# A change to a kernel

A Trainium2 kernel in Tile. Each change is traced through the code before it is run; then its result is given, and at the end why.

## The inputs

From the reference program:

~~~python
D_MODEL = 2048
BATCH = 1
SEQ = 256
DEPTH = 2
NORM_EPS = 1e-6
MIX_WIDTH = D_MODEL
CONV_CH = MIX_WIDTH // 2
CONV_K = 3
GLA_HEADS = 4
GLA_DV = (MIX_WIDTH // 2) // GLA_HEADS
GLA_DK = GLA_DV // 2
GLA_GATE_RANK = 16
GLA_GATE_TEMP = 16.0
GLA_CHUNK = 64
ATTN_HEADS = 16
ATTN_HEAD_DIM = D_MODEL // ATTN_HEADS
DILATED_GROUPS = ((128, 1), (512, 4), (2048, 16))
ATTN_BLOCK = 128
D_FF = 4 * D_MODEL
N_EVEN = (DEPTH + 1) // 2
N_ODD = DEPTH // 2
IN_SIZES = (CONV_CH, CONV_CH, CONV_CH, GLA_HEADS * GLA_DK, GLA_HEADS * GLA_DK,
            GLA_HEADS * GLA_DV, GLA_HEADS * GLA_DV, GLA_GATE_RANK)
IN_OFFSETS = tuple(int(v) for v in np.cumsum(IN_SIZES)[:-1])
IN_COLS = sum(IN_SIZES)
kernel_name = "hybrid_conv_gla_dilated_trunk"
_first_inputs = setup_inputs
_narrow_inputs = setup_inputs
~~~

The reference program's inputs, by name, type and shape:

~~~text
x: float32 [1, 256, 2048]
norm_mix_g: float32 [2, 2048]
norm_mlp_g: float32 [2, 2048]
final_norm_g: float32 [2048]
hyb_w_in: float32 [1, 2048, 6160]
conv_w: float32 [1, 3, 1024]
gla_w_gate2: float32 [1, 16, 512]
gla_b_gate: float32 [1, 512]
gla_norm_g: float32 [1, 256]
hyb_w_out: float32 [1, 2048, 2048]
attn_w_qkv: float32 [1, 2048, 6144]
attn_w_o: float32 [1, 2048, 2048]
mlp_w1: float32 [2, 2048, 8192]
mlp_w2: float32 [2, 8192, 2048]
~~~

## The kernel

This version passes the check below.

~~~python
import math
from collections import deque
from contextlib import ExitStack
import numpy as np
import concourse.bass as bass
import concourse.tile as tile
from concourse import mybir
from concourse._compat import with_exitstack
F32 = mybir.dt.float32
F32R = mybir.dt.float32r
U8 = mybir.dt.uint8
AF = mybir.ActivationFunctionType
OP = mybir.AluOpType
AX = mybir.AxisListType
P = 128
T = 256
D = 2048
NK = D // P
HEADS = 16
DH = 128
GH = 4
DK = 128
DV = 256
CONV = 1024
DFF = 8192
NCHUNK = 4
EPS = 1e-6
C_MIX0, C_MLP0, C_MIX1, C_MLP1, C_FIN = 0, 16, 32, 48, 64
C_CONV = 80
C_GLA = 104
N_VEC = 106
class Group:
    def __init__(self, src, first, n, kind, rhs, evac, korder=None):
        self.src, self.first, self.n, self.kind = src, first, n, kind
        self.rhs, self.evac, self.korder = rhs, evac, korder
        self.ps = {}
@with_exitstack
def trunk_kernel(ctx: ExitStack, tc, xin, vecs, w_in, w_gate, w_gate2, w_out, w_qkv, w_o, w1, w2, w2f,
                 cmat, dlmat, masks, out):
    nc = tc.nc
    pe, dve, act, pool = nc.tensor, nc.vector, nc.scalar, nc.gpsimd
    PSUM = bass.MemoryType.PSUM
    small = ctx.enter_context(tc.tile_pool(name="small", bufs=1))
    const = ctx.enter_context(tc.tile_pool(name="const", bufs=1))
    wts = ctx.enter_context(tc.tile_pool(name="wts", bufs=1))
    tmp = ctx.enter_context(tc.tile_pool(name="tmp", bufs=2))
    psum = ctx.enter_context(tc.tile_pool(name="psum", bufs=8, space=PSUM))
    ctx.enter_context(tc.manual_schedule())
    RAW, WB, LA, WARM = 4, 5, 4, 5
    def bank(name):
        return psum.tile([P, 512], F32, tag="ps", name=name)
    vec = small.tile([P, N_VEC], F32, name="vec")
    cm = small.tile([P, 2, P], F32, name="cm")
    ident, cums = cm[:, 0, :], cm[:, 1, :]
    ones = small.tile([P, 1], F32, name="ones")
    small.tile([P, 88], F32, name="fill")
    wts.tile([P, 16], F32, name="fill2")
    x = const.tile([P, NK, T], F32, name="x")
    gpool = tc.alloc_tile_pool(name="gla", bufs=1)
    msk = gpool.tile([P, 8, P], U8, name="msk")
    wg2 = gpool.tile([P, 512], F32, name="wg2")
    ap_ = {}
    def end_gla():
        while bg:
            advance()
        gpool.release()
        ap_["p"] = ctx.enter_context(tc.tile_pool(name="att", bufs=2, reuse_waits="tile"))
        ap_["dl"] = ap_["p"].tile([P, 2, 384], F32, bufs=1, name="dl")
        act.dma_start(ap_["dl"], dlmat)
    act.dma_start(vec, vecs)
    dve.memset(ones, 1.0)
    act.activation(tmp.tile([P, 8], F32, tag="rv", name="first")[:, :1], ones, AF.Copy)
    busy = tmp.tile([P, T], F32, tag="sqp", bufs=1, name="busy")
    pool.memset(busy, 0.0)
    p = bank("warm")
    for _ in range(WARM):
        pe.matmul(p[:, :T], lhsT=busy[:, :P], rhs=busy, start=True, stop=True)
    steps = []
    def add(g):
        for i in range(g.n):
            steps.append((g, i))
    raws, his, los = {}, {}, {}
    def parts(s):
        return (slice(0, 512), slice(512, 1024)) if s == 0 else (slice(0, 1024),)
    def load(s):
        g, i = steps[s]
        raws[s] = wts.tile([P, 1024], F32, tag="raw", bufs=RAW, name=f"raw{s}")
        for c in parts(s):
            nc.sync.dma_start(raws[s][:, c], g.src[g.first + i, :, c])
    def split_high(s):
        his[s] = wts.tile([P, 1024], F32R, tag="wh", bufs=WB, name=f"wh{s}")
        for c in parts(s):
            act.activation(his[s][:, c], raws[s][:, c], AF.Copy)
    def split_low(s):
        r = raws.pop(s)
        los[s] = wts.tile([P, 1024], F32R, tag="wl", bufs=WB, name=f"wl{s}")
        for c in parts(s):
            dve.tensor_tensor(los[s][:, c], r[:, c], his[s][:, c].bitcast(F32), op=OP.subtract)
    def mm(out_, lhsT, rhs, start, stop):
        pe.matmul(out_, lhsT=lhsT, rhs=rhs, start=start, stop=stop, skip_group_check=True)
    def three(p, wh, wl, rhs, start, stop):
        hi, lo = rhs[:, :T], rhs[:, T:]
        mm(p, wh, hi, start, False)
        mm(p, wh, lo, False, False)
        mm(p, wl, hi, False, stop)
    def part_of(g, j):
        return g.ps[j // 2][:, (j % 2) * T:(j % 2 + 1) * T]
    def sub_a(g, i, j, wh, wl):
        if j // 2 not in g.ps:
            g.ps[j // 2] = bank(f"acc{j // 2}")
        p = part_of(g, j)
        for kk in range(2):
            n = 2 * i + kk
            c = slice(kk * 512 + j * P, kk * 512 + (j + 1) * P)
            three(p, wh[:, c], wl[:, c], g.rhs(n), n == 0 and j % 2 == 0, n == 15)
    def sub_b(g, i, j, wh, wl):
        tt, kk = divmod(j, 2)
        if tt not in g.ps:
            g.ps[tt] = bank(f"accv{tt}")
        p = g.ps[tt]
        n = 2 * i + kk
        a = g.rhs(n)
        hi, lo = a[:, tt * P:(tt + 1) * P], a[:, T + tt * P:T + (tt + 1) * P]
        c = slice(kk * 512, (kk + 1) * 512)
        mm(p, hi, wh[:, c], n == 0, False)
        mm(p, lo, wh[:, c], False, False)
        mm(p, hi, wl[:, c], False, n == 15)
    def sub_g(g, i, j, wh, wl):
        if 0 not in g.ps:
            g.ps[0] = bank("accg")
        p = g.ps[0]
        for kk in range(2 * j, 2 * j + 2):
            n = 8 * i + kk
            c = slice(kk * P, (kk + 1) * P)
            three(p[:, :T], wh[:, c], wl[:, c], g.rhs(n), n == 0, n == 15)
    bg = []
    clock = [0]
    def advance():
        clock[0] += 1
        for item in bg:
            if item[1] <= clock[0]:
                wait = next(item[0], None)
                if wait is None:
                    bg.remove(item)
                else:
                    item[1] = clock[0] + wait
                return
    def spawn(gen, after=1):
        bg.append([gen, clock[0] + after])
    xs = {}
    def scale_split(k, col):
        t = const.tile([P, 2 * T], F32R, tag=f"xs{k}", name=f"xs{k}")
        g_ = vec[:, col + k:col + k + 1]
        act.activation(t[:, :T], x[:, k, :], AF.Copy, scale=g_)
        dve.scalar_tensor_tensor(t[:, T:], x[:, k, :], g_, t[:, :T].bitcast(F32),
                                 op0=OP.mult, op1=OP.subtract)
        xs[k] = t
    ssq = {}
    def square_sum(k, first=0):
        if k == first:
            ssq["a"] = const.tile([P, T], F32, tag="ssq", bufs=2, name="ssq")
            act.activation(ssq["a"], x[:, k, :], AF.Square)
            ssq["all"] = [ssq["a"]]
        else:
            sq = tmp.tile([P, T], F32, tag="sq", name="sq")
            act.activation(sq, x[:, k, :], AF.Square)
            dve.tensor_tensor(ssq["a"], ssq["a"], sq, op=OP.add)
    def square_sum_pool(k):
        if k == 0:
            ssq["p"] = const.tile([P, T], F32, tag="ssq", bufs=2, name="ssqp")
            pool.tensor_tensor(ssq["p"], x[:, k, :], x[:, k, :], op=OP.mult)
        else:
            sq = tmp.tile([P, T], F32, tag="sqp", bufs=1, name="sqp")
            pool.tensor_tensor(sq, x[:, k, :], x[:, k, :], op=OP.mult)
            pool.tensor_tensor(ssq["p"], ssq["p"], sq, op=OP.add)
    R = {}
    def rsqrt_cols(dst, src, scale, n):
        v = tmp.tile([P, 8], F32, tag="rv", name="rv")[:, :n]
        a = tmp.tile([P, 8], F32, tag="ra", name="ra")[:, :n]
        dve.tensor_scalar(v, src, scale, EPS, op0=OP.mult, op1=OP.add)
        act.activation(a, v, AF.Sqrt)
        dve.reciprocal(dst, a)
        dve.tensor_tensor(a, dst, dst, op=OP.mult)
        dve.tensor_tensor(a, a, v, op=OP.mult)
        dve.tensor_scalar(a, a, -0.5, 1.5, op0=OP.mult, op1=OP.add)
        dve.tensor_tensor(dst, dst, a, op=OP.mult)
    def norm_factor(last=False):
        p = bank("pss")
        for tt in range(2):
            for a in ssq["all"]:
                mm(p[:, tt:tt + 1], a[:, tt * P:(tt + 1) * P], ones, a is ssq["all"][0],
                   a is ssq["all"][-1])
        yield 1
        c = R["c"] = small.tile([P, 2], F32, tag="rc", bufs=2, name="rc")
        rsqrt_cols(c, p[:, :2], 1.0 / D, 2)
        yield 7
        p = bank("prb")
        for tt in range(2):
            pe.matmul(p[:, tt * P:(tt + 1) * P], lhsT=c[:, tt:tt + 1].to_broadcast([P, P]),
                      rhs=ident, start=True, stop=True)
        R["ps"] = p
        if last:
            return
        yield 1
        b = R["b"] = const.tile([P, T], F32, tag="rb", bufs=2, name="rb")
        act.activation(b, p[:, :T], AF.Copy)
        b2 = R["b2"] = const.tile([P, T], F32, tag="rb2", bufs=2, name="rb2")
        dve.tensor_tensor(b2, b, b, op=OP.mult)
        yield 1
    def grab(p, tag="u", bufs=4):
        u = tmp.tile([P, T], F32, tag=tag, bufs=bufs, name=tag)
        act.activation(u, p, AF.Copy)
        return u
    def split_into(t, v):
        act.activation(t[:, :T], v, AF.Copy)
        dve.tensor_tensor(t[:, T:], v, t[:, :T].bitcast(F32), op=OP.subtract)
    later = deque()
    def flush():
        while later:
            later.popleft()()
    def residual(k, p, col=None, last=False, mlp=False):
        if mlp:
            t = tmp.tile([P, T], F32, tag="t", bufs=3, name="t")
            dve.tensor_tensor(t, p, R["b2"], op=OP.mult)
            p = t
        dve.tensor_tensor(x[:, k, :], x[:, k, :], p, op=OP.add)
        if col is not None:
            def rest():
                if last:
                    if k == 0:
                        fp = ctx.enter_context(
                            tc.tile_pool(name="fin", bufs=1, reuse_waits="tile"))
                        xf["x"] = fp.tile([P, NK, T], F32, name="xf")
                    if k == NK - 1:
                        sq = tmp.tile([P, T], F32, tag="sq", name="sq")
                        act.activation(sq, x[:, k, :], AF.Square)
                        ssq["all"].append(sq)
                    else:
                        square_sum(k)
                    act.activation(xf["x"][:, k, :], x[:, k, :], AF.Copy,
                                   scale=vec[:, col + k:col + k + 1])
                else:
                    scale_split(k, col)
                    square_sum(k)
                if k == NK - 1 and not last:
                    spawn(norm_factor(), 15)
            later.append(rest)
    ys = {}
    def y_tile(k):
        ys[k] = const.tile([P, 2 * T], F32R, tag=f"ys{k}", name=f"ys{k}")
        return ys[k]
    gl = {"ended": 0}
    def evac_qk(pair):
        def f(j, p):
            if j == 0:
                gl["q", pair] = gpool.tile([P, 2, T], F32, tag="gq", bufs=2, name="gq")
                gl["k", pair] = gpool.tile([P, 2, T], F32, tag="gk", bufs=2, name="gk")
            u = grab(p) if pair == 0 else p
            def rest():
                if j < 2:
                    dve.scalar_tensor_tensor(gl["q", pair][:, j, :], u, DK ** -0.5, R["b"],
                                             op0=OP.mult, op1=OP.mult)
                else:
                    dve.tensor_tensor(gl["k", pair][:, j - 2, :], u, R["b"], op=OP.mult)
            if pair == 0:
                spawn(after_norm(rest))
            else:
                rest()
        return f
    def after_norm(f):
        while "b" not in R:
            yield 1
        f()
        yield 1
    def evac_v(store, i):
        def f(tt, p):
            if tt == 0:
                store[i] = (ap_["p"] if ap_ else gpool).tile([P, 2, 512], F32, tag="v", bufs=2, name="v")
            act.activation(store[i][:, tt, :], p, AF.Copy, scale=R["c"][:, tt:tt + 1])
        return f
    def evac_glow(j, p):
        t = grab(p, "sq", 2)
        ga = gl["ga"] = gpool.tile([32, T], F32, tag="ga", bufs=1, name="ga")
        dve.memset(ga, 1.0)
        def rest():
            dve.tensor_tensor(ga[:16, :], t[:16, :], R["b"][:16, :], op=OP.mult)
            spawn(gates(), 12)
        spawn(after_norm(rest), 2)
    def gates():
        la = gl["la"] = gpool.tile([P, 2, 512], F32, tag="la", bufs=1, name="la")
        ps = [bank("pz") for _ in range(2)]
        for tt in range(2):
            pe.matmul(ps[tt], lhsT=gl["ga"][:17, tt * P:(tt + 1) * P], rhs=wg2[:17, :],
                      start=True, stop=True)
        yield 3
        for tt in range(2):
            act.activation(la[:, tt, :], ps[tt], AF.Abs)
        act.activation(la, la, AF.Exp, scale=-1.0)
        act.activation(la, la, AF.Ln, bias=1.0)
        yield 1
        for tt in range(2):
            dve.scalar_tensor_tensor(la[:, tt, :], ps[tt], 0.0, la[:, tt, :], op0=OP.min,
                                     op1=OP.subtract)
        yield 1
    def gla_pair(pair):
        while gl["ended"] < pair:
            yield 1
        q, k = gl["q", pair], gl["k", pair]
        la = gl["la"]
        p = bank("pg")
        for h in range(2):
            for tt in range(2):
                c = (2 * pair + h) * P
                pe.matmul(p[:, h * T + tt * P:h * T + (tt + 1) * P], lhsT=la[:, tt, c:c + P],
                          rhs=cums, start=True, stop=True)
        yield 2
        G = gpool.tile([P, 2, T], F32, tag="G", name="G")
        act.activation(G.rearrange("p h t -> p (h t)"), p, AF.Copy)
        yield 2
        gs = gpool.tile([P, 2, 1], F32, tag="gs", name="gs")
        dve.tensor_tensor(gs, G[:, :, 63:64], G[:, :, 127:128], op=OP.add)
        AT = gpool.tile([P, 4, P], F32, tag="AT", name="AT")
        dve.memset(AT, 0.0)
        off = gpool.tile([P, 2, P], F32, tag="off", name="off")
        E, W, PS = {}, {}, {}
        def halves(t, b):
            v = t.rearrange("p h (n s b) -> p (h n) s b", s=2, b=b)
            return v[:, :, 0, :], v[:, :, 1, :]
        def expo(lv):
            b = 1 << lv
            e = E[lv] = gpool.tile([P, 2, T], F32, tag="E", bufs=2, name="E")
            if b <= 64:
                g0, g1 = halves(G, b)
                e0, e1 = halves(e, b)
                mid = g0[:, :, b - 1:b].to_broadcast([P, T // b, b])
                dve.tensor_tensor(e0, mid, g0, op=OP.subtract)
                if b < 64:
                    dve.tensor_tensor(e1, g1, mid, op=OP.subtract)
                else:
                    dve.tensor_copy(e1, g1)
        def exp(lv):
            e = E[lv]
            if lv < 7:
                act.activation(e, e, AF.Exp)
                return
            act.activation(e[:, :, 128:192], G[:, :, 128:192], AF.Exp)
            for h in range(2):
                g_, e_ = G[:, h, :], e[:, h, :]
                act.activation(e_[:, :64], g_[:, :64], AF.Exp, scale=-1.0, bias=gs[:, h, :])
                act.activation(e_[:, 64:128], g_[:, 64:128], AF.Exp, scale=-1.0,
                               bias=g_[:, 127:128])
                act.activation(e_[:, 192:], g_[:, 192:], AF.Exp, bias=g_[:, 191:192])
        def weigh(lv):
            b = 1 << lv
            w = W[lv] = gpool.tile([P, 2, T], F32, tag="W", bufs=2, name="W")
            e = E.pop(lv)
            for s, src in ((0, k), (1, q)):
                dve.tensor_tensor(halves(w, b)[s], halves(e, b)[s], halves(src, b)[s], op=OP.mult)
        def score(lv):
            p = PS[lv] = bank("psc")
            for h in range(2):
                if lv == 7:
                    w = W[lv]
                    pe.matmul(p[:, h * P:(h + 1) * P], lhsT=w[:, h, :P], rhs=w[:, h, P:],
                              start=True, stop=True)
                else:
                    for tt in range(2):
                        c = slice(tt * P, (tt + 1) * P)
                        l, r = (k, q) if lv < 0 else (W[lv], W[lv])
                        pe.matmul(p[:, (2 * h + tt) * P:(2 * h + tt + 1) * P], lhsT=l[:, h, c],
                                  rhs=r[:, h, c], start=True, stop=True)
        def merge(lv):
            p = PS.pop(lv)
            W.pop(lv, None)
            if lv == 7:
                act.activation(off.rearrange("p h t -> p (h t)"), p[:, :T], AF.Copy)
            else:
                m = msk[:, lv + 1, :].unsqueeze(1).to_broadcast([P, 4, P])
                dve.copy_predicated(AT, m, p.rearrange("p (b t) -> p b t", b=4))
        for st in range(9):
            if st < 8:
                expo(st)
                yield 2
                exp(st)
            yield 2 if st < 8 else 6
            score(st - 1)
            yield 1
            if st < 8:
                weigh(st)
            yield 2
            merge(st - 1)
            yield 1
        if pair == 0:
            r = gl["r"].rearrange("p n t -> p (n t)")
            act.activation(r, r, AF.Silu)
        yield 3
        v = gl["v"][pair]
        for h in range(2):
            po = bank("po")
            for dvt in range(2):
                c = slice(h * DV + dvt * P, h * DV + (dvt + 1) * P)
                o_ = po[:, dvt * T:(dvt + 1) * T]
                mm(o_[:, :P], v[:, 0, c], AT[:, 2 * h, :], True, True)
                mm(o_[:, P:], v[:, 0, c], off[:, h, :], True, False)
                mm(o_[:, P:], v[:, 1, c], AT[:, 2 * h + 1, :], False, True)
                yield 1
            sq = gpool.tile([P, 2, T], F32, tag="E", bufs=2, name="osq")
            act.activation(sq.rearrange("p d t -> p (d t)"), po, AF.Square)
            yield 4
            pss = bank("pos")
            for tt in range(2):
                for dvt in range(2):
                    mm(pss[:, tt:tt + 1], sq[:, dvt, tt * P:(tt + 1) * P], ones, dvt == 0,
                       dvt == 1)
            yield 1
            rc = tmp.tile([P, 2], F32, tag="orc", name="orc")
            rsqrt_cols(rc, pss[:, :2], 1.0 / DV, 2)
            yield 8
            prb = bank("porb")
            for tt in range(2):
                pe.matmul(prb[:, tt * P:(tt + 1) * P], lhsT=rc[:, tt:tt + 1].to_broadcast([P, P]),
                          rhs=ident, start=True, stop=True)
            yield 2
            rb = gpool.tile([P, T], F32, tag="orb", bufs=1, name="orb")
            act.activation(rb, prb[:, :T], AF.Copy)
            y = gpool.tile([P, 2, T], F32, tag="W", bufs=2, name="oy")
            for dvt in range(2):
                n = (2 * pair + h) * 2 + dvt
                dve.scalar_tensor_tensor(y[:, dvt, :], po[:, dvt * T:(dvt + 1) * T],
                                         vec[:, C_GLA + dvt:C_GLA + dvt + 1], rb,
                                         op0=OP.mult, op1=OP.mult)
                dve.tensor_tensor(y[:, dvt, :], y[:, dvt, :], gl["r"][:, n, :], op=OP.mult)
                split_into(y_tile(8 + n), y[:, dvt, :])
                yield 1
        gl["ended"] += 1
    def evac_r(half):
        def f(j, p):
            u = grab(p)
            n = 4 * half + j
            def rest():
                if n == 0:
                    gl["r"] = gpool.tile([P, 8, T], F32, name="r")
                pool.tensor_tensor(gl["r"][:, n, :], u, R["b"], op=OP.mult)
            later.append(rest)
        return f
    cv = {}
    def evac_conv(which, half):
        def f(j, p):
            n = 4 * half + j
            if which == "c":
                u = cv[n] = gpool.tile([P, T], F32, tag=f"cc{j}", bufs=1, name=f"cc{j}")
                act.activation(u, p, AF.Copy)
                return
            u = grab(p)
            def rest_x():
                pool.tensor_tensor(u, u, cv[n], op=OP.mult)
                pool.tensor_tensor(u, u, R["b2"], op=OP.mult)
                y = cv[n]
                w = [vec[:, C_CONV + i * 8 + n:C_CONV + i * 8 + n + 1] for i in range(3)]
                yield 3 + 2 * j
                act.activation(y, u, AF.Copy, scale=w[2])
                yield 3
                for s in (1, 2):
                    dve.scalar_tensor_tensor(y[:, s:], u[:, :T - s], w[2 - s], y[:, s:],
                                             op0=OP.mult, op1=OP.add)
            def rest_b():
                pool.tensor_tensor(u, u, R["b"], op=OP.mult)
                pool.tensor_tensor(u, u, cv[n], op=OP.mult)
                yield 4 + 2 * j
                split_into(y_tile(n), u)
            spawn(rest_x() if which == "x" else rest_b())
        return f
    at = {}
    def evac_aqk(pair):
        def f(j, p):
            if j == 0:
                at["q", pair] = ap_["p"].tile([P, 2, T], F32, tag="gq", name="aq")
                at["k", pair] = ap_["p"].tile([P, 2, T], F32, tag="gk", name="ak")
            dst = at["q" if j < 2 else "k", pair][:, j % 2, :]
            dve.tensor_tensor(dst, p, R["b"], op=OP.mult)
            if j == 3:
                (spawn(head(2 * pair), 4), spawn(head(2 * pair + 1), 5))
        return f
    def head(h):
        q, k = at["q", h // 2][:, h % 2, :], at["k", h // 2][:, h % 2, :]
        v = at["v"][h // 4]
        vc = slice((h % 4) * DH, (h % 4 + 1) * DH)
        slope = 2.0 ** (-8.0 * (h + 1) / HEADS)
        bias = ap_["p"].tile([P, 384], F32, tag="bias", name="bias")
        dve.scalar_tensor_tensor(bias, ap_["dl"][:, 0, :], slope, ap_["dl"][:, 1, :], op0=OP.mult, op1=OP.add)
        ps = bank("pqk")
        pe.matmul(ps[:, :P], lhsT=q[:, :P], rhs=k[:, :P], start=True, stop=True)
        pe.matmul(ps[:, P:384], lhsT=q[:, P:], rhs=k, start=True, stop=True)
        yield 1
        st = ap_["p"].tile([P, 3, P], F32, tag="st", name="st")
        sf = st.rearrange("p b t -> p (b t)")
        dve.scalar_tensor_tensor(sf, ps[:, :384], DH ** -0.5, bias, op0=OP.mult, op1=OP.add)
        nm = ap_["p"].tile([P, 3], F32, tag="nm", name="nm")
        dve.tensor_reduce(nm, st, axis=AX.X, op=OP.max, negate=True)
        dve.tensor_tensor(nm[:, 1:2], nm[:, 1:2], nm[:, 2:3], op=OP.min)
        z = ap_["p"].tile([P, 2], F32, tag="z", name="z")
        act.activation(sf[:, :P], sf[:, :P], AF.Exp, bias=nm[:, 0:1], accum_out=z[:, 0:1])
        act.activation(sf[:, P:], sf[:, P:], AF.Exp, bias=nm[:, 1:2], accum_out=z[:, 1:2])
        yield 2
        dve.reciprocal(z, z)
        dve.tensor_scalar(sf[:, :P], sf[:, :P], z[:, 0:1], None, op0=OP.mult)
        dve.tensor_scalar(sf[:, P:], sf[:, P:], z[:, 1:2], None, op0=OP.mult)
        yield 9
        pt = bank("ppt")
        for b in range(3):
            pe.transpose(pt[:, b * P:(b + 1) * P], st[:, b, :], ident)
        yield 1
        pT = ap_["p"].tile([P, 384], F32, tag="pT", name="pT")
        act.activation(pT, pt[:, :384], AF.Copy)
        yield 3
        po = bank("pao")
        mm(po[:, :T], v[:, 0, vc], pT[:, :T], True, False)
        mm(po[:, P:T], v[:, 1, vc], pT[:, T:], False, True)
        yield 1
        y = y_tile(h)
        split_into(y, po[:, :T])
        yield 1
    hs = {}
    def evac_h(i):
        def f(j, p):
            u = tmp.tile([P, T], F32, tag="u", bufs=4, name="u")
            act.activation(u, p, AF.Relu)
            n = 4 * i + j
            def rest():
                dve.tensor_tensor(u, u, u, op=OP.mult)
                hs[n] = const.tile([P, 2 * T], F32R, tag=f"ys{n}", name=f"hs{n}")
                split_into(hs[n], u)
            later.append(rest)
        return f
    xf = {}
    def add_mlp(layer, col, last=False):
        per = DFF // NCHUNK // 512
        for c in range(NCHUNK):
            for i in range(per):
                g = (layer * NCHUNK + c) * per + i
                add(Group(w1, g * 8, 8, "a", lambda n: xs[n], evac_h(i)))
            for i in range(4):
                g = (layer * NCHUNK + c) * 4 + i
                fin = c == NCHUNK - 1
                if last and fin and i == 3:
                    for j in range(4):
                        add(Group(w2f, 2 * j, 2, "g", lambda n: hs[n],
                                  lambda _, p, j=j: residual(12 + j, p, col, True, True)))
                    continue
                add(Group(w2, g * 8, 8, "a", lambda n: hs[n],
                          lambda j, p, i=i, fin=fin: residual(
                              4 * i + j, p, col if fin else None, last and fin, True)))
    YORDER = [0, 1, 2, 3, 8, 9, 10, 11, 12, 13, 14, 15, 4, 5, 6, 7]
    gl["v"], at["v"] = {}, {}
    X = lambda n: xs[n]
    triggers = {}
    for pair in range(2):
        add(Group(w_in, 32 * pair, 8, "a", X, evac_qk(pair)))
        if pair == 0:
            add(Group(w_gate, 0, 2, "g", X, evac_glow))
        add(Group(w_in, 32 * pair + 8, 8, "b", X, evac_v(gl["v"], pair)))
        triggers[len(steps)] = lambda pair=pair: spawn(gla_pair(pair), 6)
        if pair == 0:
            add(Group(w_in, 16, 8, "a", X, evac_r(0)))
            add(Group(w_in, 24, 8, "a", X, evac_r(1)))
    for half in range(2):
        for i, which in enumerate("cxb"):
            add(Group(w_in, 48 + 8 * (3 * half + i), 8, "a", X, evac_conv(which, half)))
    for i in range(4):
        add(Group(w_out, 8 * i, 8, "a", lambda n: ys[YORDER[n]],
                  lambda j, p, i=i: residual(4 * i + j, p, C_MLP0)))
    triggers[len(steps) + 8 * (DFF // 512 // NCHUNK)] = end_gla
    add_mlp(0, C_MIX1)
    for quad in range(4):
        add(Group(w_qkv, 24 * quad, 8, "b", X, evac_v(at["v"], quad)))
        for s in range(2):
            add(Group(w_qkv, 24 * quad + 8 + 8 * s, 8, "a", X, evac_aqk(2 * quad + s)))
    for i in range(4):
        add(Group(w_o, 8 * i, 8, "a", lambda n: ys[n],
                  lambda j, p, i=i: residual(4 * i + j, p, C_MLP1)))
    add_mlp(1, C_FIN, last=True)
    def load_x(i):
        nc.sync.dma_start(x[:, 2 * i:2 * i + 2, :], xin[:, 2 * i:2 * i + 2, :])
    def first_scale(i):
        for k in (2 * i, 2 * i + 1):
            scale_split(k, C_MIX0)
            if k < 12:
                square_sum_pool(k)
    for i in range(RAW):
        load_x(i)
        load(i)
    for s in range(LA):
        first_scale(s)
        split_high(s)
        split_low(s)
        load_x(s + 4)
        load(s + RAW)
    act.dma_start(cm, cmat)
    act.dma_start(wg2[:17, :], w_gate2)
    def first_norm():
        for k in range(12, NK):
            square_sum(k, 12)
            yield 2
        ssq["all"] = [ssq["a"], ssq["p"]]
        yield 8
        yield from norm_factor()
    spawn(first_norm(), 16)
    def load_masks():
        for i in range(2):
            m = gpool.tile([P, 2, T], F32, tag="E", bufs=2, name="mload")
            mf = m.rearrange("p h t -> p (h t)")
            nc.sync.dma_start(mf, masks[:, 512 * i:512 * (i + 1)])
            pool.tensor_copy(msk[:, 4 * i:4 * i + 4, :].rearrange("p m t -> p (m t)"), mf)
            yield 8
    spawn(load_masks(), 40)
    SUB = {"a": (sub_a, 4), "b": (sub_b, 4), "g": (sub_g, 4)}
    for s, (g, i) in enumerate(steps):
        if s in triggers:
            flush()
            triggers[s]()
        if s < 4:
            first_scale(s + 4)
        if s + LA < len(steps):
            split_high(s + LA)
        f, n = SUB[g.kind]
        wh, wl = his.pop(s), los.pop(s)
        for j in range(n):
            f(g, i, j, wh, wl)
            if j == 1:
                if s + LA < len(steps):
                    split_low(s + LA)
                if s + LA + RAW < len(steps):
                    load(s + LA + RAW)
            flush()
            if i == g.n - 1:
                if g.kind == "a" and j % 2 == 1:
                    g.evac(j - 1, part_of(g, j - 1))
                    g.evac(j, part_of(g, j))
                    del g.ps[j // 2]
                elif g.kind == "b" and j % 2 == 1:
                    g.evac(j // 2, g.ps.pop(j // 2))
                elif g.kind == "g" and j == n - 1:
                    g.evac(0, g.ps.pop(0)[:, :T])
            advance()
    flush()
    while bg:
        advance()
    for _ in norm_factor(last=True):
        pass
    xf = xf["x"]
    cuts = [0, 1, 2, 4, 6, 8, 10, 12, 14, 16]
    for a, b in zip(cuts, cuts[1:]):
        dve.tensor_tensor(xf[:, a:b, :], xf[:, a:b, :],
                          R["ps"][:, :T].unsqueeze(1).to_broadcast([P, b - a, T]), op=OP.mult)
        nc.sync.dma_start(out[:, a:b, :], xf[:, a:b, :])
def _blocks(w):
    n = w.shape[1] // 512
    return np.ascontiguousarray(
        w.reshape(8, 2, P, n, 512).transpose(3, 0, 2, 1, 4)).reshape(n * 8, P, 1024)
def _constants():
    i = np.arange(P)
    cm = np.zeros((P, 2, P), np.float32)
    cm[:, 0] = np.eye(P)
    cm[:, 1] = ((i[:, None] <= i[None, :]) & (i[:, None] // 64 == i[None, :] // 64)) / 16.0
    dl = np.zeros((P, 2, 3, P), np.float32)
    for b, (q0, k0) in enumerate(((0, 0), (P, 0), (P, P))):
        d = (q0 + i)[:, None] - (k0 + i)[None, :]
        n = (d >= 0) * ((d <= 128) * 1 + (d % 4 == 0) * 1 + (d % 16 == 0) * 1)
        dl[:, 0, b] = np.where(n > 0, -d, 0)
        dl[:, 1, b] = np.where(n > 0, np.log(np.maximum(n, 1)), -1e30)
    m = np.zeros((P, 8, P), np.float32)
    m[:, 0] = np.eye(P)
    for lv in range(7):
        b = 1 << lv
        same = i[:, None] // (2 * b) == i[None, :] // (2 * b)
        m[:, lv + 1] = same & ((i[:, None] // b) % 2 == 0) & ((i[None, :] // b) % 2 == 1)
    return cm, dl.reshape(P, 2, 384), m.reshape(P, 1024)
def _layout(x, norm_mix_g, norm_mlp_g, final_norm_g, hyb_w_in, conv_w, gla_w_gate2, gla_b_gate,
            gla_norm_g, hyb_w_out, attn_w_qkv, attn_w_o, mlp_w1, mlp_w2):
    f = lambda a: np.asarray(a)
    col = lambda v: f(v).reshape(-1, P).T
    a = {}
    a["xin"] = np.ascontiguousarray(f(x)[0].T.reshape(NK, P, T).transpose(1, 0, 2))
    a["vecs"] = np.ascontiguousarray(np.concatenate(
        [col(norm_mix_g[0]), col(norm_mlp_g[0]), col(norm_mix_g[1]), col(norm_mlp_g[1]),
         col(final_norm_g), col(conv_w[0][0]), col(conv_w[0][1]), col(conv_w[0][2]),
         col(gla_norm_g[0])], axis=1))
    w = f(hyb_w_in[0])
    ab, ac, ax, q, k, v, r, g = np.split(w, np.cumsum([1024] * 3 + [512] * 2 + [1024] * 2), axis=1)
    parts = []
    for pr in range(2):
        c = slice(pr * 256, pr * 256 + 256)
        parts += [q[:, c], k[:, c], v[:, pr * 512:pr * 512 + 512]] + [r] * (pr == 0)
    for h in range(2):
        c = slice(h * 512, h * 512 + 512)
        parts += [ac[:, c], ax[:, c], ab[:, c]]
    a["w_in"] = _blocks(np.concatenate(parts, axis=1))
    gp = np.zeros((2, P, 8, P), np.float32)
    gp[..., :16] = g.reshape(2, 8, P, 16).transpose(0, 2, 1, 3)
    a["w_gate"] = gp.reshape(2, P, 1024)
    a["w_gate2"] = np.concatenate([f(gla_w_gate2[0]), f(gla_b_gate[0])[None]], axis=0)
    wo = f(hyb_w_out[0]).reshape(NK, P, D)
    a["w_out"] = _blocks(wo[[0, 1, 2, 3, 8, 9, 10, 11, 12, 13, 14, 15, 4, 5, 6, 7]].reshape(D, D))
    w = f(attn_w_qkv[0])
    parts = []
    for quad in range(4):
        parts.append(w[:, 4096 + quad * 512:4096 + quad * 512 + 512])
        for s in range(2):
            c = quad * 512 + s * 256
            parts += [w[:, c:c + 256], w[:, 2048 + c:2048 + c + 256]]
    a["w_qkv"] = _blocks(np.concatenate(parts, axis=1))
    a["w_o"] = _blocks(f(attn_w_o[0]))
    a["w1"] = np.concatenate([_blocks(f(mlp_w1[l])) for l in range(2)])
    a["w2"] = np.concatenate([_blocks(f(mlp_w2[l]).reshape(NCHUNK, D, D)[c])
                              for l in range(2) for c in range(NCHUNK)])[:-8]
    a["w2f"] = np.ascontiguousarray(
        f(mlp_w2[1])[-D:, -512:].reshape(2, 8, P, 4, P).transpose(3, 0, 2, 1, 4)).reshape(8, P, 1024)
    a["cmat"], a["dlmat"], a["masks"] = _constants()
    return a
_ORDER = ["xin", "vecs", "w_in", "w_gate", "w_gate2", "w_out", "w_qkv", "w_o", "w1", "w2", "w2f",
          "cmat", "dlmat", "masks"]
def kernel(**inputs):
    import concourse.bacc as bacc
    from concourse.bass_utils import run_bass_kernel_spmd
    nc = bacc.Bacc("TRN2", target_bir_lowering=False, num_devices=1)
    arrays = {n: np.ascontiguousarray(v) for n, v in _layout(**inputs).items()}
    aps = {n: nc.dram_tensor(n, arrays[n].shape, mybir.dt.from_np(arrays[n].dtype),
                             kind="ExternalInput").ap() for n in _ORDER}
    out = nc.dram_tensor("out_dram", (P, NK, T), F32, kind="ExternalOutput").ap()
    with tile.TileContext(nc) as tc:
        trunk_kernel(tc, **aps, out=out)
    r = run_bass_kernel_spmd(nc, [arrays], core_ids=[0])
    o = r.results[0]["out_dram"]
    return np.ascontiguousarray(o.transpose(2, 1, 0)).reshape(1, T, D)
~~~

## The check

Each version is built for the chip and then run in the instruction-level simulator with its race detector on. The run must end, and the outputs must be finite and agree with the reference within bounds. A version can fail by a data race, a semaphore race, a deadlock, NaN or inf, wrong values, a read of memory that it has not written, or a refusal by the build. The simulator fills memory that was never written with NaN and refuses most reads of bytes that still belong to an earlier tile. Tile gives a tile its slot at its first write; tiles of one tag take their slots in the order in which the code first writes them, while other ready work may be reordered; a deadlock over slots is found when the kernel is built.

## Change 1, to the kernel above

~~~diff
--- before.py
+++ after.py
@@ -58,8 +58,8 @@
     x = const.tile([P, NK, T], F32, name="x")
     gpool = tc.alloc_tile_pool(name="gla", bufs=1)
     msk = gpool.tile([P, 8, P], U8, name="msk")
-    wg2 = gpool.tile([P, 512], F32, name="wg2")
-    ap_ = {}
+    wg2 = gpool.tile([64, 512], F32, name="wg2")
+    ap_, gl = {}, {"ended": 0}
     def end_gla():
         while bg:
             advance()
@@ -72,6 +72,9 @@
     act.activation(tmp.tile([P, 8], F32, tag="rv", name="first")[:, :1], ones, AF.Copy)
     busy = tmp.tile([P, T], F32, tag="sqp", bufs=1, name="busy")
     pool.memset(busy, 0.0)
+    pool.memset(wg2[:32, :], 0.0)
+    gl["wg3"] = gpool.tile([P, NK, P], F32R, name="wg3")
+    pool.memset(gl["wg3"].bitcast(F32), 0.0)
     p = bank("warm")
     for _ in range(WARM):
         pe.matmul(p[:, :T], lhsT=busy[:, :P], rhs=busy, start=True, stop=True)
@@ -84,15 +87,30 @@
         return (slice(0, 512), slice(512, 1024)) if s == 0 else (slice(0, 1024),)
     def load(s):
         g, i = steps[s]
+        if g.kind == "h":
+            raws[s] = wts.tile([P, 1024], F32, tag="raw", bufs=RAW, name=f"raw{s}")
+            nc.sync.dma_start(raws[s][:, :256], g.src)
+            return
         raws[s] = wts.tile([P, 1024], F32, tag="raw", bufs=RAW, name=f"raw{s}")
         for c in parts(s):
             nc.sync.dma_start(raws[s][:, c], g.src[g.first + i, :, c])
     def split_high(s):
+        if steps[s][0].kind == "h":
+            wg3 = gl["wg3"]
+            act.activation(wg3[:, :, :16], raws[s][:, :256].rearrange("p (k c) -> p k c", c=16), AF.Copy)
+            his[s] = None
+            return
         his[s] = wts.tile([P, 1024], F32R, tag="wh", bufs=WB, name=f"wh{s}")
         for c in parts(s):
             act.activation(his[s][:, c], raws[s][:, c], AF.Copy)
     def split_low(s):
         r = raws.pop(s)
+        if steps[s][0].kind == "h":
+            wg3 = gl["wg3"]
+            dve.tensor_tensor(wg3[:, :, 32:48], r[:, :256].rearrange("p (k c) -> p k c", c=16),
+                              wg3[:, :, :16].bitcast(F32), op=OP.subtract)
+            los[s] = None
+            return
         los[s] = wts.tile([P, 1024], F32R, tag="wl", bufs=WB, name=f"wl{s}")
         for c in parts(s):
             dve.tensor_tensor(los[s][:, c], r[:, c], his[s][:, c].bitcast(F32), op=OP.subtract)
@@ -105,10 +123,32 @@
         mm(p, wl, hi, False, stop)
     def part_of(g, j):
         return g.ps[j // 2][:, (j % 2) * T:(j % 2 + 1) * T]
+    s_now = [0]
+    def early(g, i, j, wh, wl):
+        if j < 3:
+            todo = [(1, jj) for jj in ((0, 1), (2, 3), ())[j]] + [(0, jj) for jj in ((), (), (0, 1))[j]]
+        else:
+            todo = [(0, 2), (0, 3)]
+        for high, jj in todo:
+            p = part_of(g, jj)
+            for kk in range(2):
+                n = 2 * i + kk
+                c = slice(kk * 512 + jj * P, kk * 512 + (jj + 1) * P)
+                hi, lo = g.rhs(n)[:, :T], g.rhs(n)[:, T:]
+                if high:
+                    mm(p, wh[:, c], hi, n == 0 and jj % 2 == 0, False)
+                    mm(p, wh[:, c], lo, False, False)
+                else:
+                    mm(p, wl[:, c], hi, False, n == 15)
     def sub_a(g, i, j, wh, wl):
+        if i == 0 and j == 0:
+            g.ps = {jj: bank(f"acc{jj}") for jj in range(2)}
         if j // 2 not in g.ps:
             g.ps[j // 2] = bank(f"acc{j // 2}")
         p = part_of(g, j)
+        if s_now[0] < 7:
+            early(g, i, j, wh, wl)
+            return
         for kk in range(2):
             n = 2 * i + kk
             c = slice(kk * 512 + j * P, kk * 512 + (j + 1) * P)
@@ -133,6 +173,11 @@
             n = 8 * i + kk
             c = slice(kk * P, (kk + 1) * P)
             three(p[:, :T], wh[:, c], wl[:, c], g.rhs(n), n == 0, n == 15)
+    def sub_h(g, i, j, wh, wl):
+        if 0 not in g.ps:
+            g.ps[0] = bank("accg")
+        for n in range(4 * j, 4 * j + 4):
+            mm(g.ps[0], gl["wg3"][:, n, :], g.rhs(n), n == 0, n == 15)
     bg = []
     clock = [0]
     def advance():
@@ -249,7 +294,6 @@
     def y_tile(k):
         ys[k] = const.tile([P, 2 * T], F32R, tag=f"ys{k}", name=f"ys{k}")
         return ys[k]
-    gl = {"ended": 0}
     def evac_qk(pair):
         def f(j, p):
             if j == 0:
@@ -279,18 +323,21 @@
             act.activation(store[i][:, tt, :], p, AF.Copy, scale=R["c"][:, tt:tt + 1])
         return f
     def evac_glow(j, p):
-        t = grab(p, "sq", 2)
-        ga = gl["ga"] = gpool.tile([32, T], F32, tag="ga", bufs=1, name="ga")
+        t = tmp.tile([P, T], F32, tag="sq", name="gt")
+        act.activation(t[:64, :], p[:64, :T], AF.Copy)
+        dve.tensor_tensor(t[:16, :], t[:16, :], p[:16, T:], op=OP.add)
+        ga = gl["ga"] = gpool.tile([64, T], F32, tag="ga", bufs=1, name="ga")
         dve.memset(ga, 1.0)
         def rest():
             dve.tensor_tensor(ga[:16, :], t[:16, :], R["b"][:16, :], op=OP.mult)
+            dve.tensor_tensor(ga[32:48, :], t[32:48, :], R["b"][32:48, :], op=OP.mult)
             spawn(gates(), 12)
         spawn(after_norm(rest), 2)
     def gates():
         la = gl["la"] = gpool.tile([P, 2, 512], F32, tag="la", bufs=1, name="la")
         ps = [bank("pz") for _ in range(2)]
         for tt in range(2):
-            pe.matmul(ps[tt], lhsT=gl["ga"][:17, tt * P:(tt + 1) * P], rhs=wg2[:17, :],
+            pe.matmul(ps[tt], lhsT=gl["ga"][:49, tt * P:(tt + 1) * P], rhs=wg2[:49, :],
                       start=True, stop=True)
         yield 3
         for tt in range(2):
@@ -479,47 +526,59 @@
             dst = at["q" if j < 2 else "k", pair][:, j % 2, :]
             dve.tensor_tensor(dst, p, R["b"], op=OP.mult)
             if j == 3:
-                (spawn(head(2 * pair), 4), spawn(head(2 * pair + 1), 5))
+                spawn(heads(pair), 4)
         return f
-    def head(h):
-        q, k = at["q", h // 2][:, h % 2, :], at["k", h // 2][:, h % 2, :]
-        v = at["v"][h // 4]
-        vc = slice((h % 4) * DH, (h % 4 + 1) * DH)
-        slope = 2.0 ** (-8.0 * (h + 1) / HEADS)
-        bias = ap_["p"].tile([P, 384], F32, tag="bias", name="bias")
-        dve.scalar_tensor_tensor(bias, ap_["dl"][:, 0, :], slope, ap_["dl"][:, 1, :], op0=OP.mult, op1=OP.add)
-        ps = bank("pqk")
-        pe.matmul(ps[:, :P], lhsT=q[:, :P], rhs=k[:, :P], start=True, stop=True)
-        pe.matmul(ps[:, P:384], lhsT=q[:, P:], rhs=k, start=True, stop=True)
+    def heads(pair):
+        hp = (2 * pair, 2 * pair + 1)
+        v = at["v"][pair // 2]
+        ps, st, z, pt, pT = {}, {}, {}, {}, {}
+        for h in hp:
+            q, k = at["q", pair][:, h % 2, :], at["k", pair][:, h % 2, :]
+            ps[h] = bank("pqk")
+            pe.matmul(ps[h][:, :P], lhsT=q[:, :P], rhs=k[:, :P], start=True, stop=True)
+            pe.matmul(ps[h][:, P:384], lhsT=q[:, P:], rhs=k, start=True, stop=True)
+        for h in hp:
+            slope = 2.0 ** (-8.0 * (h + 1) / HEADS)
+            bias = ap_["p"].tile([P, 384], F32, tag="bias", name="bias")
+            dve.scalar_tensor_tensor(bias, ap_["dl"][:, 0, :], slope, ap_["dl"][:, 1, :],
+                                     op0=OP.mult, op1=OP.add)
+            yield 1
+            s_ = st[h] = ap_["p"].tile([P, 3, P], F32, tag="st", name="st")
+            sf = s_.rearrange("p b t -> p (b t)")
+            dve.scalar_tensor_tensor(sf, ps[h][:, :384], DH ** -0.5, bias, op0=OP.mult, op1=OP.add)
+            nm = ap_["p"].tile([P, 3], F32, tag="nm", name="nm")
+            dve.tensor_reduce(nm, s_, axis=AX.X, op=OP.max, negate=True)
+            dve.tensor_tensor(nm[:, 1:2], nm[:, 1:2], nm[:, 2:3], op=OP.min)
+            zz = z[h] = ap_["p"].tile([P, 2], F32, tag="z", name="z")
+            act.activation(sf[:, :P], sf[:, :P], AF.Exp, bias=nm[:, 0:1], accum_out=zz[:, 0:1])
+            act.activation(sf[:, P:], sf[:, P:], AF.Exp, bias=nm[:, 1:2], accum_out=zz[:, 1:2])
+            yield 2
+        for h in hp:
+            sf = st[h].rearrange("p b t -> p (b t)")
+            dve.reciprocal(z[h], z[h])
+            dve.tensor_scalar(sf[:, :P], sf[:, :P], z[h][:, 0:1], None, op0=OP.mult)
+            dve.tensor_scalar(sf[:, P:], sf[:, P:], z[h][:, 1:2], None, op0=OP.mult)
+            yield 1
+        yield 7
+        for h in hp:
+            pt[h] = bank("ppt")
+            for b in range(3):
+                pe.transpose(pt[h][:, b * P:(b + 1) * P], st[h][:, b, :], ident)
         yield 1
-        st = ap_["p"].tile([P, 3, P], F32, tag="st", name="st")
-        sf = st.rearrange("p b t -> p (b t)")
-        dve.scalar_tensor_tensor(sf, ps[:, :384], DH ** -0.5, bias, op0=OP.mult, op1=OP.add)
-        nm = ap_["p"].tile([P, 3], F32, tag="nm", name="nm")
-        dve.tensor_reduce(nm, st, axis=AX.X, op=OP.max, negate=True)
-        dve.tensor_tensor(nm[:, 1:2], nm[:, 1:2], nm[:, 2:3], op=OP.min)
-        z = ap_["p"].tile([P, 2], F32, tag="z", name="z")
-        act.activation(sf[:, :P], sf[:, :P], AF.Exp, bias=nm[:, 0:1], accum_out=z[:, 0:1])
-        act.activation(sf[:, P:], sf[:, P:], AF.Exp, bias=nm[:, 1:2], accum_out=z[:, 1:2])
-        yield 2
-        dve.reciprocal(z, z)
-        dve.tensor_scalar(sf[:, :P], sf[:, :P], z[:, 0:1], None, op0=OP.mult)
-        dve.tensor_scalar(sf[:, P:], sf[:, P:], z[:, 1:2], None, op0=OP.mult)
-        yield 9
-        pt = bank("ppt")
-        for b in range(3):
-            pe.transpose(pt[:, b * P:(b + 1) * P], st[:, b, :], ident)
+        for h in hp:
+            pT[h] = ap_["p"].tile([P, 384], F32, tag="pT", name="pT")
+            act.activation(pT[h], pt[h][:, :384], AF.Copy)
+        yield 4
+        po = bank("pao")
+        for h in hp:
+            vc = slice((h % 4) * DH, (h % 4 + 1) * DH)
+            o_ = po[:, (h % 2) * T:(h % 2 + 1) * T]
+            mm(o_, v[:, 0, vc], pT[h][:, :T], h % 2 == 0, False)
+            mm(o_[:, P:], v[:, 1, vc], pT[h][:, T:], False, True)
         yield 1
-        pT = ap_["p"].tile([P, 384], F32, tag="pT", name="pT")
-        act.activation(pT, pt[:, :384], AF.Copy)
-        yield 3
-        po = bank("pao")
-        mm(po[:, :T], v[:, 0, vc], pT[:, :T], True, False)
-        mm(po[:, P:T], v[:, 1, vc], pT[:, T:], False, True)
-        yield 1
-        y = y_tile(h)
-        split_into(y, po[:, :T])
-        yield 1
+        for h in hp:
+            split_into(y_tile(h), po[:, (h % 2) * T:(h % 2 + 1) * T])
+            yield 1
     hs = {}
     def evac_h(i):
         def f(j, p):
@@ -557,7 +616,7 @@
     for pair in range(2):
         add(Group(w_in, 32 * pair, 8, "a", X, evac_qk(pair)))
         if pair == 0:
-            add(Group(w_gate, 0, 2, "g", X, evac_glow))
+            add(Group(w_gate, 0, 1, "h", X, evac_glow))
         add(Group(w_in, 32 * pair + 8, 8, "b", X, evac_v(gl["v"], pair)))
         triggers[len(steps)] = lambda pair=pair: spawn(gla_pair(pair), 6)
         if pair == 0:
@@ -596,7 +655,8 @@
         load_x(s + 4)
         load(s + RAW)
     act.dma_start(cm, cmat)
-    act.dma_start(wg2[:17, :], w_gate2)
+    act.dma_start(wg2[:16, :], w_gate2[:16, :])
+    act.dma_start(wg2[32:49, :], w_gate2)
     def first_norm():
         for k in range(12, NK):
             square_sum(k, 12)
@@ -613,8 +673,9 @@
             pool.tensor_copy(msk[:, 4 * i:4 * i + 4, :].rearrange("p m t -> p (m t)"), mf)
             yield 8
     spawn(load_masks(), 40)
-    SUB = {"a": (sub_a, 4), "b": (sub_b, 4), "g": (sub_g, 4)}
+    SUB = {"a": (sub_a, 4), "b": (sub_b, 4), "g": (sub_g, 4), "h": (sub_h, 4)}
     for s, (g, i) in enumerate(steps):
+        s_now[0] = s
         if s in triggers:
             flush()
             triggers[s]()
@@ -641,6 +702,8 @@
                     g.evac(j // 2, g.ps.pop(j // 2))
                 elif g.kind == "g" and j == n - 1:
                     g.evac(0, g.ps.pop(0)[:, :T])
+                elif g.kind == "h" and j == n - 1:
+                    g.evac(0, g.ps.pop(0))
             advance()
     flush()
     while bg:
@@ -695,9 +758,7 @@
         c = slice(h * 512, h * 512 + 512)
         parts += [ac[:, c], ax[:, c], ab[:, c]]
     a["w_in"] = _blocks(np.concatenate(parts, axis=1))
-    gp = np.zeros((2, P, 8, P), np.float32)
-    gp[..., :16] = g.reshape(2, 8, P, 16).transpose(0, 2, 1, 3)
-    a["w_gate"] = gp.reshape(2, P, 1024)
+    a["w_gate"] = np.ascontiguousarray(g.reshape(NK, P, 16).transpose(1, 0, 2)).reshape(P, 256)
     a["w_gate2"] = np.concatenate([f(gla_w_gate2[0]), f(gla_b_gate[0])[None]], axis=0)
     wo = f(hyb_w_out[0]).reshape(NK, P, D)
     a["w_out"] = _blocks(wo[[0, 1, 2, 3, 8, 9, 10, 11, 12, 13, 14, 15, 4, 5, 6, 7]].reshape(D, D))
~~~

### Trace

1. The diff, hunk by hunk.
- `wg2` becomes `[64, 512]`; `gl` is created earlier.
- GpSimd memsets `wg2[:32, :]` and a new `wg3` of `[P, NK, P]` F32R, in `gpool` under its own tag.
- `load`, `split_high` and `split_low` gain a branch for kind "h": 256 columns of a `raw` slot, results into `wg3`, no `wh` or `wl` tile.
- `early` and a changed `sub_a` reorder the matmuls of steps 0 to 6 and create both accumulator tiles at once.
- `sub_h` runs 16 matmuls into one bank, 512 columns wide.
- `evac_glow` and `gates` go from 17 to 49 contraction rows; `ga` is `[64, T]`.
- `heads(pair)` replaces two `head(h)` generators; tags `pqk`, `bias`, `st`, `nm`, `z`, `ppt`, `pT`, `pao`.
- The gate group is one step of kind "h"; two DMAs fill `wg2`; `w_gate` is packed as `[P, 256]`.

2. Gate arithmetic. `w_gate` packs row n*128+p, column c at `[p, n*16+c]`, and `rearrange("p (k c) -> p k c", c=16)` undoes this. `wg3[:, n, :16]` is the high part, `wg3[:, n, 32:48]` is `r - high`, and the rest is zero from the memset. `sub_h` with j=0 does n=0..3, with j=3 n=12..15; start at 0, stop at 15. Output rows 0-15 hold high times [hi|lo]; rows 32-47 hold low times [hi|lo]. `t[:64, :]` copies the first half and `t[:16]` adds `p[:16, T:]`. Those are the three products that `three` forms. Values close.

3. Rows of the gate matmul. `wg2` rows 0-15 are weights, 16-31 zeros from `pool.memset(wg2[:32, :], 0.0)`, 32-47 weights again, 48 bias. `ga` is 1.0 everywhere except rows 0-15 and 32-47. Row 48 gives the bias once; rows 16-31 give 1 times 0. Rows 49-63 of `wg2` are unwritten but `[:49]` excludes them. The DMA onto rows 0-15 overwrites memset bytes; Tile tracks that write after write. `ga[32:48]`, `t[32:48]` and `R["b"][32:48]` all start at partition 32, so the two SBUF inputs share a quadrant. Closed.

4. Step order of the gate load. Group 0 covers steps 0-7, so the gate is step 8. `load(8)` is issued at s=0 (0+4+4), `split_high(8)` and `split_low(8)` at s=4, `sub_h` at s=8. `his[8] = None` and `los[8] = None` satisfy the pops. All 16 `xs` exist after s=3. Triggers use `len(steps)`, so the removed step moves them too. Closed.

5. `early`. At s=0, j=0: high products for jj=0 and 1 with n=0, 1; jj=0 starts the bank, jj=1 does not. By the Trainium skill's PSUM page, `first_mm` clears the bits over the whole bank and the next matmul without it overwrites where the bit is clear, so jj=1 overwrites correctly. j=1 does jj=2, 3 in the second bank, which already exists in `g.ps`. j=2 does low products for 0, 1; j=3 for 2, 3. A middle step, s=3, is n=6, 7 with no start. Step 7 takes the ordinary path and stops at n==15. Each product occurs once. For later groups, `acc1` is created at j=0 but first written at j=2, and a slot is given at that write. Closed.

6. `heads`. For pair 0: two `pqk`, two `bias`, two `st`, two `z`, two `pT`, each within bufs=2. The waits add up to about 23 advances from spawn, and the next pair's evacuation comes at least 32 substeps later, so the chains scarcely overlap. Live banks: two `pqk`, then two `ppt`, then one `pao`, beside two accumulators; under 8. In `pao`, h even starts the bank over its first 256 columns, and h odd has start False on columns 256-511, where the bits are clear: overwrite, then add the second key block. The causal sub-block lands in `o_[:, P:]`. `accum_out` and the reciprocal stay per head. Closed.

7. New operand: `gl["wg3"].bitcast(F32)` is memset by GpSimd in SBUF, which is legal as a memory access. The matmul then reads those zero bytes as F32R. Zero splits exactly, so values are safe. Whether the builder demands a rounded producer for F32R bytes is not stated; the Trainium skill does not say. Left open, without weight by itself.

8. Space: does the added 8192 bytes per partition fit? `wg3` is 16*128*4 = 8192. `gpool` lives with `small`, `const`, `wts` and `tmp` until `end_gla`. Bytes per partition, small tiles padded to 32:
- `small`: 448 + 1024 + 32 + 352 + 64 = 1920.
- `wts`: 64 + 4*4096 + 5*4096 + 5*4096 = 57408.
- `tmp`: `rv`, `ra`, `orc` 192; `sqp` 1024; `sq` 2048; `u` 4096; `t` 3072; sum 10432.
- `const`: `x` 16384; `xs` 16*2048 = 32768; `ys` 32768; `ssq`, `rb`, `rb2` 6144; sum 88064.
- Together 157824.

9. `gpool` before the change: `msk` 1024, `wg2` 2048, `gq` 4096, `gk` 4096, `v` 8192, `ga` 1024, `la` 4096, `G` 2048, `gs` 32, `AT` 2048, `off` 1024, `E` 4096, `W` 4096, `orb` 1024, `r` 8192, `cc0` to `cc3` 4096. Sum 51232. Total before: 209056.

10. The limit. The Trainium skill's SBUF page gives 224 KiB active less a 16 KiB descriptor scratch, about 208 KiB, which is 212992 bytes. The passing code leaves 3936 bytes, consistent with its passing. After the change the total is 209056 + 8192 = 217248, over by 4256. Raising the partitions of `ga` from 32 to 64, or lowering those of `wg2`, changes nothing, since bytes are reserved on every partition. The diff takes no tile out of `gpool`, `const`, `wts` or `tmp`.

11. Could any padding estimate or shared slot recover 4256 bytes? Unpadded, the small entries differ by a few hundred bytes at most. Each tag with bufs=2 counted above is used at least twice: `gq`, `gk` and `v` by two pairs, `E` and `W` by successive levels, `rb` by four norms. `wg3` has its own tag and shares with nothing. The later phase is no concern: `att` at 28800 plus `fin` at 16384 is 45184, below the old `gpool`.

12. Weighing. Gate values, the matmul order, the head chains and slot order close. The shortfall of space is fixed when the pools are laid out and would be met before any simulated instruction, on every schedule. The open F32R question of step 7 would also be a build matter. The reservation is whether the 16 KiB scratch is really taken from this build. The forecast is a refusal by the build for lack of SBUF, from `wg3`.

Verdict before the run: the build refuses it (chance of passing: 24 in 100).

### Result

The version was refused by the build.

~~~text
ValueError: Not enough space for pool "gla" with 58.03125 kb per partition, max_allocated=0 in MemoryType.SB. There was 53.71875 kb per partition left
  Pool allocated at kernel.py:59
  line 792, in kernel: trunk_kernel(tc, **aps, out=out)
~~~

## Trying a fix

Step 10 found this fault. The pool "gla" asks 58.03125 kb, that is step 9's 51232 plus 8192 for `wg3`, while 53.71875 kb is left. A repair must free 4.3125 kb; `gl["r"]`, first written after `sub_h`, can share the slot of `wg3`.

~~~diff
--- before.py
+++ after.py
@@ -74,5 +74,5 @@
     pool.memset(busy, 0.0)
     pool.memset(wg2[:32, :], 0.0)
-    gl["wg3"] = gpool.tile([P, NK, P], F32R, name="wg3")
+    gl["wg3"] = gpool.tile([P, NK, P], F32R, tag="r", name="wg3")
     pool.memset(gl["wg3"].bitcast(F32), 0.0)
     p = bank("warm")
@@ -487,5 +487,5 @@
             def rest():
                 if n == 0:
-                    gl["r"] = gpool.tile([P, 8, T], F32, name="r")
+                    gl["r"] = gpool.tile([P, 8, T], F32, tag="r", name="r")
                 pool.tensor_tensor(gl["r"][:, n, :], u, R["b"], op=OP.mult)
             later.append(rest)
~~~

Both tiles take 8192 bytes per partition, so "gla" returns to 51232 bytes, about 50.03 kb, below 53.71875. The last reads of `wg3` are at step 8; `r` is written after step 24, so its wait looks backward and cannot deadlock. The remaining risk is the zero fill through `bitcast(F32)`, which a later build stage might refuse for F32R operands. Passing is likelier than not. Chance of passing: 77 in 100.

The patched version passed the check.

The run confirms that sharing one slot brings "gla" within its space and that nothing behind it fails the check; the patched version was not run on a chip. The patch cures the fault and takes nothing out of the change. It gives up only the separate slot: the first write of `r` now waits for the matmuls of step 8. "`r` is written after step 24" is false: `flush` runs that write at j == 2 of step 24.

## Why change 1 failed

All of a pool's slots must fit in what the other pools leave per partition. That rule comes from the message; the figure of about 208 KiB usable is from the Trainium skill's SBUF page. A tile with a tag of its own gets bytes for the whole life of its pool, however short its use. Before the change the pool fitted with 3776 bytes to spare.

On a chip. The build refuses this version, so no program exists and nothing reaches a chip.

The trace in hindsight. Steps 8 to 10 decided it, and the refusal bears out their verdict. Step 10 is false in "over by 4256": it is 4416. Its "leaves 3936 bytes" should be 3776. Step 11 repeats "recover 4256 bytes". The 160-byte gap lies between 212992 less 157824 and the message's 55008; the printed lines do not say where it goes. Step 6's "about 23 advances from spawn" omits the spawn delay of 4: 27. Its "at least 32 substeps later" should be 30, because in the adjacent "a" group `evac_aqk` first runs at j == 1 of the last step; 27 is still below that. Step 1 lists `pqk`, `ppt` and `pao` as tags, and step 6 holds `pqk` to bufs=2; both are wrong, since `bank` gives all three the tag "ps" in a pool with bufs=8, and the two tiles still fit. The patched version settles step 7's F32R doubt for the check, since it keeps `pool.memset(gl["wg3"].bitcast(F32), 0.0)` and passes, and the refusal settles step 12's reservation about the limit.

To carry over. When a change adds a resident tile to a pool in a nearly full kernel, sum every tag's bufs times padded bytes and compare with what the other pools leave. A slot at least as large, whose own tile is first written after the new tile's last use, can hold it without adding space.
